# A change to a kernel

A Trainium2 kernel in raw Bass. Each change is traced through the code before it is run; then its result is given, and at the end why.

## The inputs

From the reference program:

~~~python
D_MODEL = 1024
BATCH = 1
SEQ = 512
DEPTH = 2
DEC_BATCH = 8
DEC_SEQ = 8
PAST_LEN = 4096
PAGE_SIZE = 128
N_META = 16
H_RET = 4
DK_RET = 128
DV_RET = 128
H_HGRN = 4
DK_HGRN = 128
DV_HGRN = 128
D_RET = H_RET * DV_RET
D_HGRN = H_HGRN * DV_HGRN
D_IN_AB = 2 * H_RET * DK_RET + 2 * D_RET + 2 * H_HGRN * DK_HGRN + 2 * D_HGRN
D_MIX_AB = D_RET + D_HGRN
RET_CHUNK = 128
HGRN_CHUNK = 16
ROPE_BASE = 10000.0
D_RNN = 1024
N_LRU_BLOCKS = 8
LRU_BLOCK = D_RNN // N_LRU_BLOCKS
CONV_W_LRU = 4
LRU_C = 8.0
D_FF = 2816
CONV_W_FFN = 3
LN_EPS = 1e-5
DEEPNORM_ALPHA = (2.0 * DEPTH) ** 0.25
DEEPNORM_BETA = (8.0 * DEPTH) ** -0.25
kernel_name = 'hybrid_retention_hgrn2_rglru_convffn_step'
~~~

The reference program's inputs, by name, type and shape:

~~~text
x_prompt: float32 [1, 512, 1024]
x_sample: float32 [8, 8, 1024]
state_ret: float32 [8, 4, 128, 128]
state_hgrn: float32 [8, 4, 128, 128]
state_rglru_h: float32 [8, 1024]
state_rglru_conv: float32 [8, 3, 1024]
state_ffn_conv: float32 [2, 8, 2, 2816]
meta_tokens: float32 [16, 1024]
w_in_ab: float32 [1024, 4096]
w_out_ab: float32 [1024, 1024]
hgrn_lb_logits: float32 [3, 512]
hgrn_norm_w: float32 [128]
w_in_c: float32 [1024, 2048]
conv_w_c: float32 [4, 1024]
conv_b_c: float32 [1024]
w_gate_a: float32 [8, 128, 128]
b_gate_a: float32 [1024]
w_gate_x: float32 [8, 128, 128]
b_gate_x: float32 [1024]
lru_lambda: float32 [1024]
w_out_c: float32 [1024, 1024]
ln_mix_g: float32 [2, 1024]
ln_mix_b: float32 [2, 1024]
ln_ffn_g: float32 [2, 1024]
ln_ffn_b: float32 [2, 1024]
w_ffn_up: float32 [2, 1024, 5632]
ffn_conv_w: float32 [2, 3, 2816]
ffn_conv_b: float32 [2, 2816]
w_ffn_down: float32 [2, 2816, 1024]
~~~

## The kernel

This version passes the check below. Parts that the changes do not touch are left out, as marked.

~~~python
from contextlib import ExitStack
import numpy as np
import concourse.bass as bass
from concourse import mybir
F32 = mybir.dt.float32
F32R = mybir.dt.float32r
BF16 = mybir.dt.bfloat16
I8 = mybir.dt.int8
ALU = mybir.AluOpType
ACT = mybir.ActivationFunctionType
P = 128
D = 1024
KT = D // P
META, SEQ, NB, NS = 16, 512, 8, 8
NP = META + SEQ
T = NP + NB * NS
HT = T // 2
BLK = NP // P
TAIL = T - BLK * P
TP = NP - BLK * P
HEADS = 4
# ... lines 22 to 28 stand in the diff
LEVELS = [1, 2, 4, 8, 16, 32, 64]
CW = 4
FW = 3
LU = CW - 1 + NP + NB * (NS + CW - 1)
FU = FW - 1 + NP + NB * (NS + FW - 1)
SCRW = 624
PARTS = 4
U_OUTAB = PARTS * 2 * HEADS
U_FFN0 = U_OUTAB + KT
N_FFN = 2 * FT + KT * len(GROUPS)
U_RNN = U_FFN0 + N_FFN
# ... lines 40 to 46 stand in the diff
    order, first = [], 0
    for g, n in enumerate(GROUPS):
        for j in range(first, first + n):
            if j < SINGLE:
                order += [("u", j, g, first), ("v", j, g, first)]
            elif j % 2 == 0:
                order += [("a", j, g, first), ("b", j + 1, g, first), ("p", j, g, first), ("q", j + 1, g, first)]
        for m in range(KT):
# ... lines 55 to 64 left out
FFN = ffn_order()
# ... lines 66 to 96 left out
IN_X = {end - 3 + i: KT - 4 + 2 * i for end in (U_FFN0, U_RNN, U_FFN1) for i in range(2)}
SLOTS = 4
def kind_of(u):
    for base in (U_FFN0, U_FFN1):
        if base <= u < base + N_FFN:
            return FFN[u - base][0]
# ... lines 103 to 105 left out
def weights_at(u):
    for first in (U_FFN0, U_RNN, U_FFN1):
# ... lines 108 to 110 left out
THIRD = [end + 2 for end in (U_FFN0, U_RNN, U_FFN1)]
FOURTH = {U_FFN0 + 3: 0, U_FFN1 + 3: 2}
DEAD = META - 4
def off(u):
    if u < U_RNN or (u < U_OUTC and MIXER[u - U_RNN][0] == "r"):
        return 0
    return META if u >= U_FFN1 and FFN[min(u, U_ALL - 1) - U_FFN1][0] == "d" else DEAD
def wid(u):
    return (T - off(u)) // 2
HALF = KT * P // 2
PRODUCTS = 7
STREAM = [(u, i) for u in range(U_ALL) for i in range(1 if single(u) else 2)]
INDEX = {place: n for n, place in enumerate(STREAM)}
PLACES = [(u, i) for u, i in STREAM if u not in IN_X]
# ... lines 125 to 131 stand in the diff
def transfers(u, i):
    return 1 if single(u) or second(u) else 2
def made(u, i=0):
    return INDEX[u, i] - 1
LOADED = {}
for _n, (_u, _i) in enumerate(STREAM):
    _before = STREAM[_n - RAWS] if _n >= RAWS else None
    LOADED[_u, _i] = (LOADED[_before] if _before else 0) + (16 * transfers(_u, _i) if _n >= 2 else 0)
def slot(u, i=0):
    return PLACE_OF[u, i] % SLOTS
def unit_tiles(u):
    for base in (U_FFN0, U_FFN1):
        if base <= u < base + N_FFN and FFN[u - base][0] == "d":
            return GROUPS[FFN[u - base][2]]
    return KT
# ... lines 147 to 158 left out
PARAM, NPARAM = layout([
    ("ln_mix_g", 2 * KT), ("ln_mix_b", 2 * KT), ("ln_ffn_g", 2 * KT), ("ln_ffn_b", 2 * KT),
    ("conv_w_c", CW * KT), ("conv_b_c", KT), ("b_gate_a", KT), ("b_gate_x", KT), ("lru_lambda", KT),
    ("ffn_conv_w", 2 * FW * FT), ("ffn_conv_b", 2 * FT), ("lb", 3 * HEADS), ("norm_w", 1),
    ("h0", KT * NB), ("lconv0", KT * NB * (CW - 1)), ("fconv0", 2 * FT * NB * (FW - 1)),
])
SMALL, NSMALL = layout([
    ("h_p", KT), ("h_s", KT * NB), ("lc_p", KT * (CW - 1)), ("lc_s", KT * NB * (CW - 1)),
    ("fc_p", 2 * FT * (FW - 1)), ("fc_s", 2 * FT * NB * (FW - 1)),
])
PLACE = [0, 2, 1, 3]
# ... lines 170 to 173 left out
def constants():
# ... lines 175 to 179 left out
    put("mean_d", np.full((P, P), 1.0 / D))
    put("mean_h", np.full((P, P), 1.0 / P))
    half = P // 2
# ... lines 183 to 191 left out
    off = np.where(tail < TP, tail, (tail - TP) % NS)
# ... lines 193 to 195 left out
    for g in gamma:
        full = np.where(i[None, :] >= i[:, None], g ** np.maximum(i[None, :] - i[:, None], 0.0), 0.0) * scale
        part = np.zeros((P, TAIL))
        ok = (seq[None, :] == seq[:, None]) & (off[None, :] >= off[:, None])
        part[:TAIL] = np.where(ok, g ** np.maximum(off[None, :] - off[:, None], 0.0), 0.0) * scale
        dm += [full, full[::-1, ::-1], part]
        wq.append(np.tile(np.concatenate([g ** (i + 1.0), g ** (P - i * 1.0), g ** (off + 1.0)]), (P, 1)))
# ... lines 203 to 205 left out
        col[:TAIL, 2] = g ** (length - 1.0 - off) * scale
# ... lines 207 to 214 left out
    put("eps", np.full((P, 1), EPS))
# ... lines 216 to 228 left out
def trunk(nc, xT, xP, weights, gates, params, consts, tables, s_ret, s_hgrn, yT, ret_out, hgrn_out, small_out):
    with ExitStack() as ctx:
# ... lines 231 to 235 left out
        whi = sb("whi", [P, SLOTS, KT * P], F32R)
# ... lines 237 to 239 left out
        hhi = sb("hhi", [P, KT, T], F32R)
        hlo = sb("hlo", [P, KT, T], F32R)
        at_stage = schedule()
        Y = sb("Y", [P, KT, T])
        scratch_at = nc.sbuf_base
        S = sb("S", [P, 13, SCRW])
# ... lines 246 to 250 left out
        W_SUMS = nc.dram_tensor("weight_sums", (len(PAIRS), P, 4 * HALF), F32, kind="Internal").ap()
# ... lines 252 to 261 left out
        GW = S0[:].rearrange("p a b c -> p (a b c)")
        PS = ctx.enter_context(nc.psum_tensor("PS", [P, 8, 512], F32))
        acc = [PS[:, 0:2, :], PS[:, 2:4, :]]
        SC = PS[:, 4:6, :].rearrange("p a b -> p (a b)")
        OT = PS[:, 6:8, :].rearrange("p a b -> p (a b)")
        SO = PS[:, 7, P:3 * P].rearrange("p (a b) -> p a b", a=2)
# ... lines 268 to 285 left out
        w_first = [[sem(f"weights{i}_half{j}_loaded") for j in range(2)] for i in range(2)]
        w_first_hi, w_first_lo = sem("first_weights_hi"), sem("first_weights_lo")
        w_hi, w_lo = sem("weights_hi"), sem("weights_lo")
        full = [sem("acc0_full"), sem("acc1_full")]
        free = [sem("acc0_free"), sem("acc1_free")]
# ... lines 291 to 311 left out
        u_sb, conv, gel, hmul, h_hi, h_lo = (sem("u_in_sbuf"), sem("conv_done"), sem("gelu_done"), sem("h_ready"),
                                             sem("h_hi_ready"), sem("h_lo_ready"))
        sq_ok, sums, ln_ps, var, ln_r, ln_c, ln_x = (
# ... lines 315 to 322 left out
        w_sums = [sem(f"weight_sums_of_group{i}") for i in range(2 * (len(GROUPS) - 1))]
# ... lines 324 to 326 left out
        xt_sum, xt_hi, xt_lo = sem("input_sums_made"), sem("input_sums_hi"), sem("input_sums_lo")
# ... lines 328 to 335 left out
        def steps(eng, chain):
            count = {}
            def done(ins, signal=None, value=None):
                s = chain if signal is None else signal
                count[id(s)] = count.get(id(s), 0) + 1
                ins.then_inc(s, 1)
                eng.wait_ge(s, value or count[id(s)])
            return done
        def high(u, i=0):
            if u in IN_X:
                return xhi[:, IN_X[u]:IN_X[u] + 2, :].rearrange("p a b -> p (a b)")[:, 0:KT * P]
            return whi[:, slot(u, i), :]
        def low(u, i=0):
            if u in IN_X:
                return xlo[:, IN_X[u]:IN_X[u] + 2, :].rearrange("p a b -> p (a b)")[:, 0:KT * P]
            return wlo[:, slot(u, i), :]
# ... lines 352 to 355 left out
        def slot_used(eng, u):
            eng.wait_ge(full[u % 2], u // 2 + 1)
        def place_used(eng, place):
# ... lines 359 to 363 left out
            else:
                b = second(u)
                eng.wait_ge(prod, PRODUCTS * PAIRS.index(u - b) + (2, 4, 6, 7)[2 * b + i])
        def weights_ready(eng, u, i=0):
            if u < 2:
                eng.wait_ge(w_first_lo, 3 + u)
            else:
                eng.wait_ge(w_lo, made(u, i))
        def width(u, i):
            return HALF if second(u) and i else unit_tiles(u) * P
        def raw_of(u, i=0):
            return raw[:, INDEX[u, i] % RAWS, 0:width(u, i)]
        def pair_place(ua, i):
            return (ua + i // 4, i // 2 % 2), slice(i % 2 * HALF, i % 2 * HALF + HALF)
# ... lines 378 to 385 left out
        def span(half, at=0):
            w = (T - at) // 2
            return slice(at + half * w, at + half * w + w)
        R_F, R_HQ, R_HG = 0, 1, 2
        R_K, R_KS, R_Q, R_QS, R_RG = 3, 4, 5, 6, 7
        KL, QR, G, HAT, HO, HSQ, VT, RAT, RO, RSQ, KK = range(11)
# ... lines 392 to 418 left out
        def in_two(base, other, dims):
            return bass.AP(tensor=S, offset=base.offset,
                           ap=[list(base.ap[0]), [other.offset - base.offset, 2]] + dims)
# ... lines 422 to 426 left out
        def _(sp):
            lb_at, lb_n = PARAM["lb"]
            for k in range(KT):
                load_x(sp, k)
            sp.dma_start(lbl, params[:, lb_at:lb_at + lb_n]).then_inc(lb_loaded, 16)
            for k in (6, 7):
                sp.wait_ge(x_loaded[k], 16)
            def load_weights(u, i):
                at = INDEX[u, i]
                if at >= RAWS:
                    weights_ready(sp, *STREAM[at - RAWS])
                to, loaded = raw[:, at % RAWS, :], w_raw[at % RAWS]
                first, last = slice(0, HALF), slice(HALF, 2 * HALF)
                if single(u):
                    n = unit_tiles(u) * P
# ... lines 442 to 448 stand in the diff
                    else:
                        sp.dma_start(to, W_SUMS[n, :, 2 * HALF:]).then_inc(loaded, 16)
                elif i:
                    sp.dma_start(to[:, first], W_SUMS[n, :, HALF:2 * HALF]).then_inc(loaded, 16)
                    sp.dma_start(to[:, last], weights[u, :, last]).then_inc(loaded, 16)
                else:
                    sp.dma_start(to[:, first], weights[u, :, first]).then_inc(loaded, 16)
                    sp.dma_start(to[:, last], W_SUMS[n, :, first]).then_inc(loaded, 16)
            for u, i in STREAM[2:]:
                if u == 4:
                    sp.dma_start(M[:], tables).then_inc(tables_loaded, 16)
# ... lines 460 to 462 left out
                if u == 4:
                    sp.dma_start(CH[:], consts[:, NKEPT:]).then_inc(consts_loaded, 16)
                    sp.dma_start(C[:], consts[:, 0:NKEPT]).then_inc(consts_loaded, 16)
                    sp.dma_start(W[:], params).then_inc(loaded, 16)
                for at, n_heads, rows in ((U_OUTAB + 2, 2 * HEADS - 1, (R_F, R_HQ, R_HG)),
                                          (U_OUTAB + 5, 2 * HEADS, (R_K, R_KS, R_Q, R_QS, R_RG))):
                    if u == at:
                        sp.wait_ge(mix_hi, n_heads)
                        for k in rows:
                            sp.dma_start(Y[:, k, :], xT[k * P:k * P + P, :]).then_inc(x_loaded[k], 16)
                if u == U_RNN - 1:
                    sp.wait_ge(prod, PRODUCTS * PER_LAYER)
                    sp.dma_start(GW, gates).then_inc(gw_loaded, 16)
            for half in range(2):
                for n, m in enumerate(STORED[half]):
                    if half and m == KT - 1:
                        sp.wait_ge(last_row, 1)
                    else:
                        sp.wait_ge(ln_x, (3 * 2 + half) * KT + (ACT_ORDER.index(m) if half else n) + 1)
                    if half == n == 0:
                        sp.dma_start(small_out, small).then_inc(y_out, 16)
                    sp.dma_start(yT[m * P:m * P + P, span(half, META)], Y[:, m, span(half, META)]).then_inc(y_out, 16)
            sp.wait_ge(y_out, 16 * 2 * KT + 16)
        @block.gpsimd
        def _(pool):
# ... lines 488 to 490 left out
            def store_states(n):
                pool.wait_ge(st_new, n + 1)
                dst = hgrn_out if is_h(n) else ret_out
                pool.dma_start(dst[1:1 + NB, n // 2, :, :].rearrange("b d v -> d b v"),
                               S0[:, n % 2, :, :]).then_inc(st_out, 16)
                pool.dma_start(dst[0, n // 2, :, :], Sc[:, BLK + 1, :]).then_inc(st_out, 16)
            def clear_scores():
# ... lines 498 to 506 stand in the diff
                          "s2": sums[:, :, 2 * HALF:3 * HALF]}[source]
                if step:
                    pool.wait_ge(w_sums[group], 16 * step)
                dst = sums[:, :, to * HALF:to * HALF + HALF]
                if add:
                    pool.dma_start(dst, source, accum_op=ALU.add).then_inc(w_sums[group], 16)
                else:
                    pool.dma_start(dst, source).then_inc(w_sums[group], 16)
# ... lines 515 to 519 left out
            for n in range(2 * HEADS):
# ... lines 521 to 527 left out
                for group in range(2):
                    sum_step(group, n)
            pool.wait_ge(st_out, 32 * 2 * HEADS)
            def add_second_half(ln, i, of_square):
# ... lines 532 to 540 left out
                cols = span(1, off_ln(ln))
                pool.tensor_tensor(z[:, cols], z[:, cols], row[:, cols], ALU.add).then_inc(half_sums, 1)
            def low_row(ln, half, m):
                pool.wait_ge(x_hi, KT + ln * N_GROUPS + groups_done(half, m))
                cols = span(half, off_ln(ln))
                pool.tensor_tensor(xlo[:, m, cols], Y[:, m, cols],
                                   xhi[:, m, cols].bitcast(F32), ALU.subtract).then_inc(x_lo, 1)
            for ln in range(3):
# ... lines 549 to 555 left out
                low_row(ln, 0, 0)
                low_row(ln, 0, 1)
                add_second_half(ln, 1, False)
                add_second_half(ln, 1, True)
                low_row(ln, 0, 2)
                add_second_half(ln, 2, False)
                add_second_half(ln, 2, True)
                for m in range(3, KT):
# ... lines 564 to 572 stand in the diff
            cols = span(1, off_ln(3))
            pool.wait_ge(ln_ps, 8)
            pool.wait_ge(mu_copied, 1)
            for m in POOL_ROWS:
                pool.tensor_tensor(Y[:, m, cols], Y[:, m, cols], s(MU)[:, cols], ALU.subtract).then_inc(pool_row, 1)
            pool.wait_ge(r_copied, 1)
            for i, m in enumerate(POOL_ROWS):
                pool.wait_ge(pool_row, i + 1)
                pool.tensor_tensor(Y[:, m, cols], Y[:, m, cols], s(RSTD)[:, cols], ALU.mult).then_inc(pool_row, 1)
        @block.tensor
        def _(pe):
            def products(dst, wh, wl, h, lo, first, last, onto=False):
                pe.matmul(dst, wh, h, start=first, stop=False, skip_group_check=onto)
                pe.matmul(dst, wh, lo, start=False, stop=False, skip_group_check=onto)
                return pe.matmul(dst, wl, h, start=False, stop=last, skip_group_check=onto)
            def gemm(u, hi, lo, k_ready=None, k0=0, both=False, side=None, per=1):
                n = unit_tiles(u)
                for k in range(n):
                    if k_ready:
                        pe.wait_ge(k_ready, k0 + k // per + 1)
                    cols = slice(k * P, k * P + P)
                    for i in range(2 if both else 1):
                        a = acc_of(u + i)
                        if u == 0 and k % 4 == 0:
                            pe.wait_ge(w_first_lo, k // 2 + i + 1)
                        elif k == 0:
                            weights_ready(pe, u + i)
                        if k == 0 and u + i in FOURTH:
                            pe.wait_ge(ln_c, KT * (2 * FOURTH[u + i] + 2))
                        elif k == 0 and u + i >= 2:
                            pe.wait_ge(free[(u + i) % 2], (u + i) // 2)
                        for half in range(2):
                            t = span(half, off(u + i))
                            mm = products(a[:, half, 0:wid(u + i)], high(u + i)[:, cols], low(u + i)[:, cols],
                                          hi[:, k, t], lo[:, k, t], k == 0, k == n - 1)
                        if k == n - 1:
                            mm.then_inc(full[(u + i) % 2], 1)
                    if side:
# ... lines 611 to 616 stand in the diff
                if half == 0 and k == 0:
                    weights_ready(pe, u)
                    if norm is not None:
                        pe.wait_ge(ln_c, KT * (2 * norm + 1))
                    elif third is None:
                        pe.wait_ge(free[u % 2], u // 2)
                elif half and k == 0 and third is not None:
                    pe.wait_ge(y_half, 8 * third + 3 + u % 2)
                dst = acc_of(u)[:, half, 0:wid(u)] if third is None else PS[:, 5 + 2 * (u % 2), 0:wid(u)]
                t = span(half, off(u))
                mm = products(dst, high(u)[:, cols], low(u)[:, cols],
                              hi[:, k, t], lo[:, k, t], k == 0, k == n - 1)
                if k == n - 1 and half:
                    mm.then_inc(full[u % 2], 1)
                elif k == n - 1 and signal is not None:
                    mm.then_inc(signal, 1)
            def last_tiles(u, ln):
                n = unit_tiles(u)
                for half in range(2):
                    for i in range(4):
                        for k in range(n):
                            half_product(u + i, half, k, hhi, hlo, first_half, ln if i > 1 else None)
# ... lines 639 to 644 left out
            def first_tiles(u, ln):
                for half in range(2):
                    lags = LAGS if half == 0 else [0, 0]
                    for step in range(KT + max(lags)):
                        if step < KT:
                            pe.wait_ge(x_lo, KT * (1 + 2 * ln + half) + step + 1)
                        for i, lag in enumerate(lags):
                            if 0 <= step - lag < KT:
                                half_product(u + i, half, step - lag, xhi, xlo, None if i else opened)
                        if half == 0 and step == 2:
                            moments_of_second_half(ln, False)
                        elif half == 0 and step == 3:
# ... lines 657 to 662 left out
            def turn_keys(n):
# ... lines 664 to 670 left out
                for a, w in blocks():
                    mm = pe.transpose(SC[0:w, a:a + P], keys_row(n, a, a + w), const("ident"))
                mm.then_inc(kt_ps, 1)
            def turn_values(n):
# ... lines 675 to 678 left out
                for a, w in blocks():
                    mm = pe.transpose(OT[0:w, a:a + P], s(VT, a, a + w), const("ident"))
                mm.then_inc(vt_ps, 1)
            def diagonal(n):
# ... lines 683 to 685 left out
                for a, w in blocks():
                    mm = pe.matmul(OT[0:w, a:a + w], keys_row(n, a, a + w), Y[:, R_HQ, a:a + w], start=True, stop=True)
                mm.then_inc(sc_ps, 1)
            def level(n, i):
# ... lines 690 to 694 left out
                for c in range(BLK // 2):
                    queries = in_two(s(KL, ODD + c * P), s(QR, EVEN + c * P + sz), within)
                    out = bank[:, 0:2 * P].rearrange("p (e c w) -> p e c w", e=2, c=BLK // 2)[:, :, c, :]
                    mm = pe.matmul(out, s(KK, c * P, c * P + P), queries, start=True, stop=True)
                a, w = BLK * P, level_width(sz) - BLK * P
                if w:
                    mm = pe.matmul(bank[0:w, 2 * P:2 * P + w // 2], s(KL, a, a + w), right_half(QR, sz, a, a + w),
                                   start=True, stop=True)
                mm.then_inc(sc_ps, 1)
            def retention_scores(n):
                pe.wait_ge(st_new, n)
                for a, w in blocks():
                    mm = pe.matmul(OT[0:w, a:a + w], Y[:, R_K, a:a + w], Y[:, R_Q, a:a + w], start=True, stop=True)
                mm.then_inc(sc_ps, 1)
            def steps_of_states(n):
# ... lines 710 to 713 left out
                for b in range(BLK + 1):
                    w = P if b < BLK else TP
                    mm = pe.matmul(SC[:, b * P:b * P + P], kT[0:w, b, :], v[0:w, b, :], start=True, stop=True)
                mm.then_inc(ds_ps, 1)
                products_with_sample_states(n)
            def products_with_sample_states(n):
                pe.wait_ge(st_in[n % 2], 16 * (n // 2 + 1))
                for r in range(2):
                    for g in range(4):
                        c = NP + 32 * r
                        mm = pe.matmul(SO[32 * g:32 * g + 32, r, :], q_state(n, c, c + 32), S0[:, n % 2, 4 * r + g, :],
                                       start=True, stop=True, tile_position=(0, 32 * g))
                mm.then_inc(so_ps, 1)
            def outputs(n):
                v = V[:, n % 2, :, :]
                at = at_row(n)
                for b in range(BLK):
                    a = PLACE[b] * P
                    mm = pe.matmul(OT[:, a:a + P], v[:, PLACE[b], :], s(at, a, a + P), start=True, stop=(b == 0))
                    if b == 1:
                        pe.wait_ge(sc_ok, n + 1)
                    if b:
                        mm = pe.matmul(OT[:, a:a + P], Sc[:, b, :], q_state(n, a, a + P), start=False, stop=True)
# ... lines 737 to 743 left out
            def sample_steps(n):
# ... lines 745 to 748 left out
                for c in range(2):
                    mm = pe.matmul(OT[:, 512 * c:512 * c + 512], kT[0:TAIL, BLK, :],
                                   VX[0:TAIL, 4 * c:4 * c + 4, :].rearrange("p b v -> p (b v)"), start=True, stop=True)
                mm.then_inc(dx_ps, 1)
            def mean_of(row):
                for half in range(2):
                    mm = pe.matmul(PS[:, 4 + half, 0:HT], const("mean_h"), s(row, half * HT, half * HT + HT),
                                   start=True, stop=True)
                mm.then_inc(st_ps, 1)
# ... lines 758 to 781 left out
            def moments_of_first_half(ln):
                pe.wait_ge(sums, ln + 1)
                for i in range(2):
                    mm = pe.matmul(PS[:, 4 + 2 * i, 0:wid_ln(ln)], const("mean_d"), s(Z0 + i)[:, span(0, off_ln(ln))],
                                   start=True, stop=True)
                mm.then_inc(ln_ps, 1)
            def moments_of_second_half(ln, last):
                w, cols = wid_ln(ln), span(1, off_ln(ln))
                squares = SQ_BANK[ln][1]
                if ln < 3:
                    pe.wait_ge(last_sums, 2 * ln + 1 + last)
                    mm = pe.matmul(PS[:, squares if last else 5, 0:w], const("mean_d"), s(Z0 + last)[:, cols],
                                   start=True, stop=True)
                    if last:
                        mm.then_inc(ln_ps, 1)
                    return
                if not last:
                    pe.wait_ge(half_sums, 6 * ln + 5)
                    pe.matmul(PS[:, 5, 0:w], const("mean_d"), s(Z0)[:, cols], start=True, stop=False)
                    return
                pe.wait_ge(half_sums, 6 * ln + 6)
                pe.matmul(PS[:, squares, 0:w], const("mean_d"), s(Z1)[:, cols], start=True, stop=False)
                pe.wait_ge(y_half, 8 * ln + 8)
                pe.matmul(PS[:, 5, 0:w], const("mean_d"), Y[:, KT - 1, cols], start=False, stop=True)
                pe.wait_ge(sq_ok, (KT + 4) * ln + KT + 4)
                pe.matmul(PS[:, squares, 0:w], const("mean_d"), s(T1)[:, cols], start=False, stop=True).then_inc(ln_ps, 1)
            def pair_of_tiles(ua):
                n = PAIRS.index(ua)
                w, half = wid(ua), KT // 2
                parts = [span(0, off(ua)), span(1, off(ua))]
# ... lines 812 to 820 left out
                for i, (moving, bank) in enumerate(order):
                    if i == 0 and (kind_of(ua) == "p" or n % PER_LAYER == 0):
                        pe.wait_ge(free[ua % 2], ua // 2 - 1)
                        pe.wait_ge(free[(ua + 1) % 2], (ua + 1) // 2 - 1)
                    if i == 1 and n % PER_LAYER == 0:
                        pe.wait_ge(xt_lo, KT * (n // PER_LAYER + 1))
# ... lines 827 to 831 left out
                    if i % 2 == 0:
                        weights_ready(pe, *place)
                    for k in range(half):
                        cols = slice(k * P, k * P + P)
                        h, lo = moving(k)
                        mm = products(PS[:, bank, 0:w], high(*place)[:, which][:, cols], low(*place)[:, which][:, cols], h, lo,
                                      k == 0 and i < 4, k == half - 1, i >= 4)
                        if i == PRODUCTS - 1 and k < 2:
                            mm.then_inc(full[(ua + k) % 2], 1)
                    mm.then_inc(prod, 1)
            def ffn(layer):
                ub = U_FFN0 if layer == 0 else U_FFN1
                for i, (kind, j, g, first) in enumerate(FFN):
                    if kind in ("a", "p"):
                        pair_of_tiles(ub + i)
                    elif kind in ("b", "q"):
                        pass
                    elif i == N_FFN - 4:
# ... lines 850 to 857 stand in the diff
                        gemm(ub + i, xhi, xlo)
            pe.wait_ge(cleared, 1)
            for _ in range(4):
                pe.matmul(PS[:, 7, 0:HT], s(HAT, 0, P), s(HAT, 0, HT), start=True, stop=True)
            gemm(0, xhi, xlo, x_lo, 0, both=True, side=head_side)
            for u in range(2, U_OUTAB):
                gemm(u, xhi, xlo, side=head_side)
            gemm(U_OUTAB, hhi, hlo, mix_lo, 0, both=True, side=head_side)
            for m in range(2, KT - 4):
                gemm(U_OUTAB + m, hhi, hlo)
            last_tiles(U_OUTAB + KT - 4, 0)
            ffn(0)
            def gates(m):
                pe.wait_ge(xc_ok, m + 1)
                if m == 0:
                    pe.wait_ge(free[(U_RNN + 2) % 2], (U_RNN + 2) // 2 + 1)
                for g in range(2):
                    if m:
                        pe.wait_ge(gate_sb, 2 * m - 1 + g)
                    for half in range(2):
                        mm = pe.matmul(PS[:, 4 + 2 * g + half, 0:HT], GW[:, g * D + m * P:g * D + m * P + P],
                                       Y[:, m, half * HT:half * HT + HT], start=True, stop=True)
                    mm.then_inc(gate_ps, 1)
            first_tiles(U_RNN, 1)
            pe.wait_ge(gw_loaded, 16)
            for i in range(3, len(MIXER)):
                gemm(U_RNN + i, xhi, xlo)
                for m in GATES_AFTER.get(i, ()):
                    gates(m)
            gemm(U_OUTC, hhi, hlo, r_lo, 0, both=True, per=2)
            for m in range(2, KT - 4):
                gemm(U_OUTC + m, hhi, hlo)
# ... lines 890 to 892 left out
        def _(act):
            done = steps(act, act_s)
            def wait_full(u):
                act.wait_ge(full[u % 2], u // 2 + 1)
            def weights_hi(u, i=0):
# ... lines 898 to 906 left out
                act.activation(high(u, i)[:, 0:n], raw_of(u, i), ACT.Copy).then_inc(w_hi, 1)
            def first_hi(i, j):
                half = KT * P // 2
                cols = slice(j * half, j * half + half)
                act.wait_ge(w_first[i][j], 16)
                act.activation(whi[:, i, cols], raw[:, i, cols], ACT.Copy).then_inc(w_first_hi, 1)
            def evac_head(n, part):
                u = PARTS * n + part
                wait_full(u)
                a = acc[u % 2]
                f = free[u % 2]
# ... lines 918 to 978 left out
            def mixed(n):
                act.wait_ge(mixn, n + 1)
                done(act.activation(hhi[:, n, :], s(sq_row(n)), ACT.Copy), mix_hi)
# ... lines 982 to 1002 left out
            def squares(u, m):
                act.wait_ge(free[u % 2], u // 2 + 1)
                done(act.activation(s(T0 + m % 2, off(u)), Y[:, m, off(u):], ACT.Square), sq_ok)
            def layer_norm(ln, u):
# ... lines 1007 to 1013 left out
                def mean(half):
                    act.wait_ge(ln_ps, 2 * ln + half + 1)
                    done(act.activation(s(T1)[:, span(half, at)], PS[:, 4 + half, 0:w], ACT.Square), mu_sq)
                    if ln == 3 and half:
                        act.activation(s(MU)[:, span(half, at)], PS[:, 4 + half, 0:w], ACT.Copy).then_inc(mu_copied, 1)
                def root(half):
# ... lines 1020 to 1023 left out
                    if ln == 3 and half:
                        act.activation(s(RSTD)[:, span(half, at)], v, ACT.Exp, scale=-0.5).then_inc(r_copied, 1)
# ... lines 1026 to 1068 left out
                for m in ACT_ORDER:
                    if m in POOL_ROWS:
                        act.wait_ge(pool_row, len(POOL_ROWS) + POOL_ROWS.index(m) + 1)
                    else:
                        act.wait_ge(ln_c, 7 * KT + m + 1)
                    y = Y[:, m, span(1, at)]
                    done(act.activation(y, y, ACT.Identity, scale=par("ln_ffn_g", KT + m), bias=par("ln_ffn_b", KT + m)), ln_x)
            def ffn(layer):
                ub = U_FFN0 if layer == 0 else U_FFN1
                at, mid = off(ub), off(ub) + wid(ub)
                act.wait_ge(pads, 2 * layer + 1)
                def history(j):
                    jj = layer * FT + j
# ... lines 1082 to 1085 left out
                def first_tap(j):
                    jj = layer * FT + j
                    act.wait_ge(u_sb, layer * (FT + KT) + j + 1)
# ... lines 1089 to 1094 left out
                    done(act.activation(S[:, 2 + j % 2, at:FU - FW + 1], r[:, at:at + n], ACT.Identity,
                                        scale=par("ffn_conv_w", (layer * FW) * FT + j),
                                        bias=par("ffn_conv_b", layer * FT + j)), tapped)
                def smooth(j):
                    act.wait_ge(conv, layer * FT + j + 1)
                    row = S[:, 2 + j % 2, at:FU - FW + 1]
                    done(act.activation(row, row, ACT.Gelu_apprx_tanh), gel)
                def keep_product(n, i):
                    act.wait_ge(prod, PRODUCTS * n + i + 1)
                    w, kind = wid(ub), kind_of(PAIRS[n])
                    row, c, bank = {0: (0, 0, 0), 1: (0, 1, 1), 4: (1, 1, 0)}[i]
                    done(act.activation(columns_of(PAIR_ROWS[kind][row], w)[:, c, :], PS[:, BANKS[kind][bank], 0:w],
                                        ACT.Copy), p_kept)
                def high_of_h(j, first):
                    act.wait_ge(h_made, layer * (FT - SINGLE) + j - SINGLE + 1)
                    done(act.activation(hhi[:, j - first, at:], s(4 + j % 2, at), ACT.Copy), h_hi)
                def block_of_pairs(u, j, first):
                    n, follows = PAIRS.index(u), kind_of(u + 4) == "a"
# ... lines 1113 to 1115 left out
                    if n % PER_LAYER == 0:
# ... lines 1117 to 1144 left out
                def input_sums_hi(k):
                    w = wid(ub)
                    if layer == 0:
                        act.wait_ge(st_out, 32 * 2 * HEADS)
                    for r in range(2):
                        act.wait_ge(xt_sum, KT * layer + 2 * k + r + 1)
                        act.activation(XT[:, 2 * r:2 * r + 2, 0, k, 0:w], columns_of((KEPT, MORE)[r], w),
                                       ACT.Copy).then_inc(xt_hi, 1)
                for i, (kind, j, g, first) in enumerate(FFN):
                    u = ub + i
                    if kind == "a":
                        block_of_pairs(u, j, first)
                    if kind in ("a", "b", "p", "q"):
                        continue
                    if kind == "d" and g == len(GROUPS) - 1:
# ... lines 1160 to 1164 left out
                    jj = layer * FT + j
                    if kind == "u":
# ... lines 1167 to 1171 left out
                        smp = a[:, 1, NP - mid:wid(u)].rearrange("p (b s) -> p b s", b=NB)
# ... lines 1173 to 1178 left out
                        done(act.activation(r[:, FW - 1 + at:FW - 1 + mid], a[:, 0, 0:wid(u)], ACT.Copy))
                        wait_full(u)
                        done(act.activation(tail[:, :, FW - 1:], smp, ACT.Copy))
                        done(act.activation(r[:, FW - 1 + mid:FW - 1 + NP], a[:, 1, 0:NP - mid], ACT.Copy), u_sb,
                             layer * (FT + KT) + j + 1)
                        act.sem_inc(free[u % 2], 1)
                        done(act.activation(out_small("fc_p", jj * (FW - 1), FW - 1), r[:, NP:NP + FW - 1], ACT.Copy))
                        done(act.activation(batches(out_small("fc_s", jj * NB * (FW - 1), NB * (FW - 1))),
                                            tail[:, :, NS:], ACT.Copy))
                    elif kind == "v":
                        smooth(j)
                        if 1 <= j <= KT // 2:
                            input_sums_hi(j - 1)
# ... lines 1192 to 1198 stand in the diff
                            squares(u, j)
                layer_norm(2 * layer + 1, ub + N_FFN - 4)
            def split_x(k):
                act.wait_ge(x_loaded[k], 16)
                done(act.activation(xhi[:, k, :], Y[:, k, :], ACT.Copy), x_hi)
            act.preload_act_table_set("natural_log_exp_and_others")
            for j in range(2):
                for i in range(2):
                    cols = slice(j * HALF, j * HALF + HALF)
                    act.dma_start(raw[:, i, cols], weights[i, :, cols]).then_inc(w_first[i][j], 16)
# ... lines 1209 to 1245 left out
            def branch(u, m):
# ... lines 1247 to 1261 left out
                done(act.activation(r[:, n + HT:n + NP], a[:, 1, 0:NP - HT], ACT.Copy), u_sb, FT + m + 1)
                act.sem_inc(free[u % 2], 1)
# ... lines 1264 to 1279 left out
            def gelu(u, m):
# ... lines 1281 to 1283 left out
                done(act.activation(halves(pair(GEL, m % 2)[:, DEAD:]), acc[u % 2][:, :, 0:wid(u)], ACT.Gelu_apprx_tanh),
                     free[u % 2], u // 2 + 1)
            def mix_high(p):
                act.wait_ge(hmul, p + 1)
                done(act.activation(hhi[:, 2 * p:2 * p + 2, DEAD:], by_row(GEL)[:, :, DEAD:], ACT.Copy), r_hi)
            act.wait_ge(pads, 2)
            act.wait_ge(half_b, 1)
            for i, (kind, m) in enumerate(MIXER):
# ... lines 1292 to 1305 left out
                if kind == "r":
# ... lines 1307 to 1318 left out
        def _(dve):
            done = steps(dve, dve_s)
            tt, ts, stt = dve.tensor_tensor, dve.tensor_scalar, dve.scalar_tensor_tensor
            def wait_full(u):
                dve.wait_ge(full[u % 2], u // 2 + 1)
            def free_of(u):
                dve.wait_ge(free[u % 2], u // 2 + 1)
            def weights_lo(u, i=0):
# ... lines 1327 to 1330 left out
                tt(low(u, i)[:, 0:n], raw_of(u, i), high(u, i)[:, 0:n].bitcast(F32), ALU.subtract).then_inc(w_lo, 1)
            def first_lo(i, j):
                half = KT * P // 2
                cols = slice(j * half, j * half + half)
                dve.wait_ge(w_first_hi, 2 * j + i + 1)
                tt(wlo[:, i, cols], raw[:, i, cols], whi[:, i, cols].bitcast(F32), ALU.subtract).then_inc(w_first_lo, 1)
# ... lines 1337 to 1492 left out
            def add_square(ln, m, cols=None):
                cols = cols or slice(off_ln(ln), T)
# ... lines 1495 to 1527 left out
            def layer_norm(u, ln, from_x):
                which, layer = ("ffn" if ln % 2 else "mix"), ln // 2
                w, at = wid_ln(ln), off_ln(ln)
                def add_half(i, half):
# ... lines 1532 to 1546 left out
                    if half:
                        dve.sem_inc(free[(u + i) % 2], 1)
# ... lines 1549 to 1552 left out
                def last_sum(of_square):
                    cols = span(1, at)
# ... lines 1555 to 1630 left out
            def ffn(layer):
                ub = U_FFN0 if layer == 0 else U_FFN1
# ... lines 1633 to 1637 left out
                def input_sums(k):
                    dve.wait_ge(ln_x, (4 * layer + 2) * KT)
                    x = [[Y[:, KT // 2 * low_rows + k, span(t, at)] for t in range(2)] for low_rows in range(2)]
                    (t1, t2), (t3, t4) = ([columns_of(row, w)[:, c, :] for c in range(2)] for row in (KEPT, MORE))
                    done(tt(t1, x[0][0], x[0][1], ALU.subtract))
                    done(stt(t2, t1, -1.0, x[1][1], ALU.mult, ALU.subtract), xt_sum)
                    done(tt(t3, x[1][1], x[0][1], ALU.subtract))
                    done(stt(t4, t2, -1.0, x[1][0], ALU.mult, ALU.subtract), xt_sum)
                def input_sums_lo(k):
                    if layer == 0:
                        dve.wait_ge(st_out, 32 * 2 * HEADS)
                    for r in range(2):
                        dve.wait_ge(xt_hi, KT * layer + 2 * k + r + 1)
                        done(tt(XT[:, 2 * r:2 * r + 2, 1, k, 0:w], columns_of((KEPT, MORE)[r], w),
                                XT[:, 2 * r:2 * r + 2, 0, k, 0:w].bitcast(F32), ALU.subtract), xt_lo)
                def pair_rows(n, j, i):
                    ua, kind = PAIRS[n], kind_of(PAIRS[n])
                    dve.wait_ge(prod, PRODUCTS * n + i + 1)
                    dve.wait_ge(p_kept, 3 * n + (2 if i < 4 else 3))
                    kept, (more, d) = columns_of(PAIR_ROWS[kind][0], w), (
                        columns_of(PAIR_ROWS[kind][1], w)[:, c, :] for c in range(2))
                    b, c, e = (PS[:, BANKS[kind][q], 0:w] for q in (1, 2, 3))
                    of_u = kind == "a"
                    cuts = [slice(0, NP - mid), slice(NP - mid, w)] if of_u else [slice(0, w)]
# ... lines 1662 to 1675 left out
                    elif i == 4:
                        dve.sem_inc(free[ua % 2], 1)
                        for h, out in enumerate(rows(j + 1, 1)):
                            done(stt(out, part(d, h), -1.0, part(more, h), ALU.mult, ALU.subtract))
                    elif i == 5:
                        for h, out in enumerate(rows(j, 1)):
                            done(tt(out, part(d, h), part(b, h), ALU.add), u_sb if h else None,
                                 layer * (FT + KT) + j + 1 if h else None)
                    else:
                        done(stt(rows(j + 1, 0)[0], d, -1.0, c, ALU.mult, ALU.subtract), u_sb if of_u else None,
                             layer * (FT + KT) + j + 2 if of_u else None)
                        dve.sem_inc(c_done, 1)
                        dve.sem_inc(free[(ua + 1) % 2], 1)
                def gated_row(j):
                    dve.wait_ge(gel, layer * FT + j + 1)
# ... lines 1691 to 1694 left out
                def low_of_h(j, first):
                    dve.wait_ge(h_hi, hb + j + 1)
                    done(tt(hlo[:, j - first, at:], s(4 + j % 2, at), hhi[:, j - first, at:].bitcast(F32), ALU.subtract),
                         h_lo)
                def block_of_pairs(u, j, first):
                    n, follows = PAIRS.index(u), kind_of(u + 4) == "a"
# ... lines 1701 to 1733 left out
                def later_taps(j):
                    dve.wait_ge(tapped, layer * (FT - SINGLE) + j - SINGLE + 1)
                    r, y = S[:, j % 2, at:], S[:, 2 + j % 2, at:FU - FW + 1]
                    m = FU - FW + 1 - at
                    for q in range(1, FW):
                        done(stt(y, r[:, q:q + m], par("ffn_conv_w", (layer * FW + q) * FT + j), y,
                                 ALU.mult, ALU.add), conv if q == FW - 1 else None)
                for i, (kind, j, g, first) in enumerate(FFN):
                    u = ub + i
                    jj = layer * FT + j
                    if kind == "a":
                        block_of_pairs(u, j, first)
                    elif kind == "u":
                        for v in weights_at(u):
                            weights_lo(*v)
                        u_n = layer * (FT + KT) + j
# ... lines 1750 to 1752 left out
                        done(ts(y, r[:, 0:n], par("ffn_conv_w", (layer * FW) * FT + j),
                                par("ffn_conv_b", layer * FT + j), ALU.mult, ALU.add))
                        for q in range(1, FW):
                            done(stt(y, r[:, q:q + n], par("ffn_conv_w", (layer * FW + q) * FT + j), y,
                                     ALU.mult, ALU.add), conv if q == FW - 1 else None)
                    elif kind == "v":
                        for v in weights_at(u):
                            weights_lo(*v)
                        if 1 <= j <= KT // 2:
                            input_sums_lo(j - 1)
# ... lines 1763 to 1766 left out
                        done(tt(ht[:, at:mid], a[:, 0, 0:wid(u)], y[:, at:mid], ALU.mult))
                        done(tt(ht[:, mid:NP], a[:, 1, 0:NP - mid], y[:, mid:NP], ALU.mult))
                        yt = y[:, NP + FW - 1:FU].rearrange("p (b s) -> p b s", b=NB)[:, :, 0:NS]
                        done(tt(batches(ht[:, NP:T]), a[:, 1, NP - mid:wid(u)].rearrange("p (b s) -> p b s", b=NB), yt,
                                ALU.mult), free[u % 2], u // 2 + 1)
                        dve.wait_ge(h_hi, hb + j + 1)
                        done(tt(hlo[:, j - first, at:], s(4 + j % 2, at), hhi[:, j - first, at:].bitcast(F32), ALU.subtract),
# ... lines 1774 to 1780 stand in the diff
            def lambda_rows():
                dve.wait_ge(lam_a, 1)
                e, z, z2, q = (lam[:, i * KT:i * KT + KT] for i in (0, 2, 3, 4))
                done(ts(z2, e, 2.0, None, ALU.add))
                done(dve.reciprocal(z, z2))
                done(tt(z, z, e, ALU.mult))
                done(tt(z2, z, z, ALU.mult))
# ... lines 1788 to 1843 left out
            def convolve(m):
                dve.wait_ge(u_sb, FT + m + 1)
# ... lines 1846 to 1864 left out
            first = slice(NP, T, NS)
# ... lines 1866 to 1882 left out
            def gated(p):
                for m in (2 * p, 2 * p + 1):
                    free_of(U_RNN + MIXER.index(("g", m)))
                live = by_row(GEL)[:, :, DEAD:]
                done(tt(live, by_row(SCAN)[:, :, DEAD:], live, ALU.mult), hmul)
            def mix_low(p):
                dve.wait_ge(r_hi, p + 1)
                two = slice(2 * p, 2 * p + 2)
                done(tt(hlo[:, two, DEAD:], by_row(GEL)[:, :, DEAD:], hhi[:, two, DEAD:].bitcast(F32), ALU.subtract), r_lo)
# ... lines 1892 to 1941 left out
        for kind, j, g, first in FFN:
# ... lines 1943 to 1952 left out
    for kind, m in MIXER:
# ... lines 1954 to 2003 left out
~~~

## The check

Each version is built for the chip and then run in the instruction-level simulator with its race detector on. The run must end, and the outputs must be finite and agree with the reference within bounds. A version can fail by a data race, a semaphore race, a deadlock, NaN or inf, wrong values, a read of memory that it has not written, or a refusal by the build. The simulator fills memory that was never written with NaN and refuses most reads of bytes that still belong to an earlier tile.

## Change 1, to the kernel above

~~~diff
--- before.py
+++ after.py
@@ -22,7 +22,7 @@
 PAST = 4096
 DFF = 2816
 FT = DFF // P
-GROUPS = [6, 8, 8]
+GROUPS = [4, 4, 6, 8]
 ALPHA = float((2.0 * 2) ** 0.25)
 EPS = 1e-5
 LRU_C = 8.0
@@ -40,7 +40,7 @@
 U_OUTC = U_RNN + 2 * KT
 U_FFN1 = U_OUTC + KT
 U_ALL = U_FFN1 + N_FFN
-SINGLE = 6
+SINGLE = 4
 SUM_STEPS = [(0, "a21", False), (1, "a11", False), (0, "a22", True), (1, "a21", True),
              (2, "s1", False), (2, "a11", True), (3, "s2", False), (3, "a12", True)]
 def ffn_order():
@@ -125,7 +125,8 @@
 PLACE_OF = {place: n for n, place in enumerate(PLACES)}
 PAIRS = [u for u in range(U_ALL) if kind_of(u) in ("a", "p")]
 PER_LAYER = len(PAIRS) // 2
-PER_GROUP = PER_LAYER // (len(GROUPS) - 1)
+GROUP_OF = [layer * (len(GROUPS) - 1) + FFN[u - base][2] - 1 for layer, base in enumerate((U_FFN0, U_FFN1))
+            for u in PAIRS if base <= u < base + N_FFN]
 RAWS = 4
 def second(u):
     return kind_of(u) in ("b", "q")
@@ -442,7 +443,7 @@
                     sp.dma_start(to[:, 0:n], weights[u, :, 0:n]).then_inc(loaded, 16)
                     return
                 n = PAIRS.index(u - second(u))
-                sp.wait_ge(w_sums[n // PER_GROUP], 16 * len(SUM_STEPS))
+                sp.wait_ge(w_sums[GROUP_OF[n]], 16 * len(SUM_STEPS))
                 if second(u):
                     if i:
                         sp.dma_start(to[:, first], weights[u, :, last]).then_inc(loaded, 16)
@@ -498,9 +499,9 @@
                 pool.memset(s(HAT), 0.0).then_inc(cleared, 1)
             def sum_step(group, step):
                 first, last = slice(0, HALF), slice(HALF, 2 * HALF)
-                n = group * PER_GROUP
-                units = weights[PAIRS[n]:PAIRS[n] + 2 * PER_GROUP].rearrange("(n t) p c -> t p n c", t=2)
-                sums = W_SUMS[n:n + PER_GROUP].rearrange("n p c -> p n c")
+                n, count = GROUP_OF.index(group), GROUP_OF.count(group)
+                units = weights[PAIRS[n]:PAIRS[n] + 2 * count].rearrange("(n t) p c -> t p n c", t=2)
+                sums = W_SUMS[n:n + count].rearrange("n p c -> p n c")
                 to, source, add = SUM_STEPS[step]
                 source = {"a11": units[0][:, :, first], "a12": units[0][:, :, last], "a21": units[1][:, :, first],
                           "a22": units[1][:, :, last], "s1": sums[:, :, 0:HALF],
@@ -564,9 +565,9 @@
                     low_row(ln, 0, m)
                 for m in range(KT):
                     low_row(ln, 1, m)
-                if ln:
+                for group in ((2,), (3,), (4, 5))[ln]:
                     for step in range(len(SUM_STEPS)):
-                        sum_step(1 + ln, step)
+                        sum_step(group, step)
             for i in range(3):
                 for of_square in (False, True):
                     add_second_half(3, i, of_square)
@@ -611,6 +612,22 @@
                         side(u, k)
                         if both:
                             side(u + 1, k)
+            def two_down_tiles(u, late, k0):
+                n = unit_tiles(u)
+                for ks in (range(n - late), range(n - late, n)):
+                    for i in range(2):
+                        for k in ks:
+                            pe.wait_ge(h_lo, k0 + k + 1)
+                            cols = slice(k * P, k * P + P)
+                            if k == 0:
+                                weights_ready(pe, u + i)
+                                pe.wait_ge(free[(u + i) % 2], (u + i) // 2)
+                            for half in range(2):
+                                t = span(half, off(u + i))
+                                mm = products(acc[(u + i) % 2][:, half, 0:wid(u + i)], high(u + i)[:, cols],
+                                              low(u + i)[:, cols], hhi[:, k, t], hlo[:, k, t], k == 0, k == n - 1)
+                            if k == n - 1:
+                                mm.then_inc(full[(u + i) % 2], 1)
             def half_product(u, half, k, hi, lo, signal=None, third=None, norm=None):
                 n = unit_tiles(u)
                 cols = slice(k * P, k * P + P)
@@ -850,8 +867,11 @@
                         last_tiles(ub + i, 2 * layer + 1)
                     elif i > N_FFN - 4:
                         pass
+                    elif kind == "d" and j == 0:
+                        two_down_tiles(ub + i, 2 if g else 1, FT * layer + first)
                     elif kind == "d":
-                        gemm(ub + i, hhi, hlo, h_lo, FT * layer + first)
+                        if j > 1:
+                            gemm(ub + i, hhi, hlo)
                     elif i == 0:
                         first_tiles(ub, 2 * layer)
                     elif i > 1 and ub + i not in THIRD:
@@ -1192,7 +1212,9 @@
                         act.wait_ge(free[u % 2], u // 2 + 1)
                         done(act.activation(hhi[:, j - first, at:], s(4 + j % 2, at), ACT.Copy), h_hi)
                     else:
-                        if layer == 0 and g == 0 and j == 0:
+                        if g == 0 and j == 0:
+                            input_sums_hi(KT // 2 - 1)
+                        if layer == 0 and g == 1 and j == 0:
                             done(act.activation(lam[:, 0:KT], par("lru_lambda", 0, KT), ACT.Abs))
                             done(act.activation(lam[:, 0:KT], lam[:, 0:KT], ACT.Exp, scale=-1.0), lam_a)
                         if g == len(GROUPS) - 1 and j < KT - 4:
@@ -1774,7 +1796,11 @@
                              h_lo)
                     elif kind == "d":
                         add_tile(u, j, g == 0, 2 * layer + 1 if g == len(GROUPS) - 1 else None)
-                        if layer == 0 and g == 0 and j == 0:
+                        if g == 0 and j == 0:
+                            input_sums(KT // 2 - 1)
+                        elif g == 0 and j == 1:
+                            input_sums_lo(KT // 2 - 1)
+                        if layer == 0 and g == 1 and j == 0:
                             lambda_rows()
                     if kind == "u" and 1 <= j <= KT // 2:
                         input_sums(j - 1)
~~~

### Trace

1. The diff, in order:
   - `GROUPS = [4, 4, 6, 8]`: group sizes, `N_FFN`, the unit numbers inside and after the first FFN, and the count of `w_sums` semaphores.
   - `SINGLE = 4`: tiles 0..3 are single, 4..21 are paired.
   - `GROUP_OF` replaces `PER_GROUP`.
   - SP: waits on `w_sums[GROUP_OF[n]]`.
   - `sum_step`: per-group `n, count`.
   - Pool `ln` loop: which group is summed after which norm.
   - `two_down_tiles`: a new PE loop over two down units; banks 0–3, `h_lo`, `free`, `full`.
   - PE `ffn`: d0 and d1 go to it; later d units use `gemm` without `h_lo`.
   - ACT: `input_sums_hi(3)` at the first d of group 0; `lam` rows moved to group 1.
   - DVE: `input_sums(3)` after d0, `input_sums_lo(3)` after d1; `lambda_rows` moved.

2. Counts. 4+4+6+8 = 22 = `FT`. `N_FFN` = 44 + 8·4 = 76. In `ffn_order`, 4 singles give 8 units and 9 tile pairs give 36, so 44, plus 32 d units: 76. With `U_OUTAB` = 32: `U_FFN0` = 40, `U_RNN` = 116, `U_OUTC` = 132, `U_FFN1` = 140, `U_ALL` = 216. All are even, so bank parity `u % 2` holds. Group starts 4, 8 and 14 are even, so `j % 2 == 0` never splits a pair over two groups.

3. `GROUP_OF`. Each pair of tiles yields an "a" and a "p" entry: 4, 6 and 8 entries for g = 1, 2, 3, so `PER_LAYER` = 18. The list is 0×4, 1×6, 2×8, 3×4, 4×6, 5×8. `w_sums` has 2·3 = 6 entries, indices 0..5. `PAIRS` and `FFN` are defined above its line. In bounds.

4. `sum_step`. For group 1: n = 4, count = 6, units `PAIRS[4]` to +12. Units of one group's pairs run a,b,p,q,a,b,p,q without a gap, so `(n t)` with t=2 gives firsts and seconds. `sums` takes rows 4..9. Group 2 starts at 10 with 8 rows, group 5 at 28 with 8, ending at 36 = `len(PAIRS)`. The largest transfer is 8 rows, as in the earlier grouping. Accumulating steps wait `16 * step` on their own group's semaphore; this meets the Trainium skill's DMA warning that an accumulate beside another access of its bytes loses writes unless the earlier DMA's semaphore is awaited.

5. Is every group summed before it is wanted? The head loop runs `sum_step(group, n)` for group 0 and 1, n = 0..7, eight steps each. Then ln 0 does 2, ln 1 does 3, ln 2 does 4 and 5: all six, once each. Group 2 (layer 0, g=3) is issued after the norm ahead of layer 0's FFN. Group 3 follows ln 1, and groups 4 and 5 follow ln 2, ahead of layer 1's FFN. SP waits for 128 of the right semaphore. No Pool step waits on something that a summed weight must first produce: `sum_step` waits only on its own `w_sums`. Closed against deadlock.

6. `two_down_tiles`, g = 0: n = 4, late = 1. Order: d0 k=0,1,2; d1 k=0,1,2; d0 k=3; d1 k=3. In layer 0, d0 = 48 and d1 = 49. At k=0 the waits are `free[0] >= 24` and `free[1] >= 24`. Unit 47 (v of j=3) is odd, and its `free` comes from DVE's `tt(batches(...), free[u % 2], u // 2 + 1)` = 24, before `hlo` of j=3. So PE's first pass needs only earlier work. g = 1: n=4, late=2, ks 0,1 then 2,3. g = 3: n=8, ks 0..5 then 6,7. k=0 always falls in the first pass, so start and waits are hit once; k = n-1 falls in the second, so `full` is incremented once per unit, d0 before d1.

7. Does interleaving two open groups spoil accumulation? d0 sits in `acc[0]` (banks 0,1) and d1 in `acc[1]` (banks 2,3), each half in its own bank. The Trainium skill (PSUM) says `first_mm` clears bits of its own 2 KiB bank in the written quadrants, so d1's start leaves d0's bits alone. Half width is at most 592/2 = 296 columns, within a bank.

8. Does d1, now starting before the last `h_lo`, enter banks still read after a pair? For p at n, `free[ua % 2]` rises at i == 4 and `free[(ua + 1) % 2]` in the final `else` (i = 6), after `p_kept` 3n+3 has been awaited. d1 = ua+3 has the parity of ua+1, so it waits until the last product rows are formed. d0 waits on exactly what `gemm` waited on at k=0. No new PSUM access escapes a wait.

9. Can d1's weights deadlock, since d0 now finishes only after d1's first pass? `weights_ready(pe, u + i)` needs `w_lo` of d1. Slots go round four places, so d1's place holds a unit two or more back, already multiplied. The body of `weights_at` and where `add_tile` sits relative to `weights_lo` are left out. DVE's printed v branch calls `weights_lo` first; if one step ahead were the rule, ACT at d0 would have to produce d1 before its new wait. That order lies in lines 1160–1164, unseen. No printed line makes d1's weights depend on d0's `full`.

10. Later d units call `gemm(ub + i, hhi, hlo)` with no `h_lo` wait. PE has already waited `h_lo >= k0 + n` in d1's last k, and its stream is in program order. In the last group, j = 2,3 go through `gemm` and i = 72 = `N_FFN - 4` through `last_tiles`; j = 1 is skipped because d0's call covers it. All eight d units are made once.

11. Input sums. u and v cover j = 1..3, so k = 0..2; the new calls give k = 3. DVE at d0: `add_tile` (Y row 0), then `input_sums(3)` reads Y rows 3 and 7. Does group 0's residual update change them first? Tiles d3 and d7 come later in DVE's order, and `done` waits for completion. Values are intact.

12. Hand-over for k = 3: `xt_sum` reaches 8, ACT waits 7 and 8, raises `xt_hi` to 8, DVE's `input_sums_lo(3)` waits 7, 8 and raises `xt_lo` to 8. PE waits `KT * 1` = 8 at i == 1; layer 1 wants 16. ACT at d0 waits for DVE, which waits `full` of d0; neither waits on ACT's later steps except for weights, as in step 9. KEPT and MORE are overwritten only after `input_sums_lo(2)` at v of j=3.

13. Could `keep_product` of the first pair overwrite KEPT while DVE still reads it? Product 0 does not wait on `xt_lo`. But PE waits `free[ua % 2] >= ua // 2 - 1`, which for ua = 56 is 27: unit 52 (d4) freed. DVE frees d4 after finishing `input_sums_lo(3)` at d1. Ordered whatever the row numbers.

14. `hhi` rows 0..3 rewritten by group 1: the h row needs `prod` of pairs that PE issues after d7, and the Trainium skill (TensorE) states matmuls start and complete in program order. So d7's reads have ended. ACT's wait on `h_made` counts `FT - SINGLE` = 18 rows a layer.

15. `lam`: ACT and DVE move to the same place (layer 0, g = 1, j = 0), still paired through `lam_a`; its use is in the RNN layer, later. SP's `PRODUCTS * PER_LAYER` = 126 before `GW` is loaded matches 18·7.

16. Weighing: no certain fault was found. The riskiest new access is DVE's and ACT's k = 3 input sum, moved among the d units; `free[ua % 2] >= ua // 2 - 1` and `xt_lo >= KT` close it. What remains is a deadlock over d1's weights in unseen lines, and hidden code tied to the old grouping. The forecast is a pass.

Verdict before the run: it passes the check (chance of passing: 78 in 100).

### Result

The version passed the check.

## Why change 1 passed

A near version failed with a data race:

~~~text
RaceCondition: Single-core race (core 0)
WRITE(whi) without proper synchronization with prior op READ(whi) which is PE instruction #2789, but this WRITE is only synchronized with PE instructions through #2784.
Prior Instruction I-4311 :  PE Matmult out=[dt.float32@PS_set+1536:[[4096, 128], [1, 296]]] in=[dt.float32r@xlo_set+296:[[4736, 128], [1, 296]], dt.float32r@whi_set+3072:[[4096, 128], [1, 128]]] start_tensor_calc=False stop_tensor_calc=False tile_size=(128, 128) tile_position=(0, 0) 
[cut]
~~~

From that version to this one:

~~~diff
--- before.py
+++ after.py
@@ -23,5 +23,5 @@
 DFF = 2816
 FT = DFF // P
-GROUPS = [4, 6, 6, 6]
+GROUPS = [4, 4, 6, 8]
 ALPHA = float((2.0 * 2) ** 0.25)
 EPS = 1e-5
@@ -126,5 +126,6 @@
 PAIRS = [u for u in range(U_ALL) if kind_of(u) in ("a", "p")]
 PER_LAYER = len(PAIRS) // 2
-PER_GROUP = PER_LAYER // (len(GROUPS) - 1)
+GROUP_OF = [layer * (len(GROUPS) - 1) + FFN[u - base][2] - 1 for layer, base in enumerate((U_FFN0, U_FFN1))
+            for u in PAIRS if base <= u < base + N_FFN]
 RAWS = 4
 def second(u):
@@ -443,5 +444,5 @@
                     return
                 n = PAIRS.index(u - second(u))
-                sp.wait_ge(w_sums[n // PER_GROUP], 16 * len(SUM_STEPS))
+                sp.wait_ge(w_sums[GROUP_OF[n]], 16 * len(SUM_STEPS))
                 if second(u):
                     if i:
@@ -499,7 +500,7 @@
             def sum_step(group, step):
                 first, last = slice(0, HALF), slice(HALF, 2 * HALF)
-                n = group * PER_GROUP
-                units = weights[PAIRS[n]:PAIRS[n] + 2 * PER_GROUP].rearrange("(n t) p c -> t p n c", t=2)
-                sums = W_SUMS[n:n + PER_GROUP].rearrange("n p c -> p n c")
+                n, count = GROUP_OF.index(group), GROUP_OF.count(group)
+                units = weights[PAIRS[n]:PAIRS[n] + 2 * count].rearrange("(n t) p c -> t p n c", t=2)
+                sums = W_SUMS[n:n + count].rearrange("n p c -> p n c")
                 to, source, add = SUM_STEPS[step]
                 source = {"a11": units[0][:, :, first], "a12": units[0][:, :, last], "a21": units[1][:, :, first],
@@ -869,6 +870,7 @@
                     elif kind == "d" and j == 0:
                         two_down_tiles(ub + i, 2 if g else 1, FT * layer + first)
-                    elif kind == "d" and j > 1:
-                        gemm(ub + i, hhi, hlo)
+                    elif kind == "d":
+                        if j > 1:
+                            gemm(ub + i, hhi, hlo)
                     elif i == 0:
                         first_tiles(ub, 2 * layer)
~~~

The place most easily broken is PE's dispatch of the second down tile. `two_down_tiles` already multiplies d0 and d1, so j = 1 must emit nothing. Here `elif kind == "d":` catches every remaining down unit and the inner `if j > 1:` skips j = 1.

In the near version the test was `elif kind == "d" and j > 1:`. A d unit with j = 1 failed it and fell through the chain to `elif i > 1 and ub + i not in THIRD`, whose body is `gemm(ub + i, xhi, xlo)`. d1 was thus multiplied again, with x as moving operand.

The message shows that second multiplication: `xlo` as moving operand, output at 1536 = 3·512, bank 3, the second half of `acc[1]`, and `whi_set+3072` = slot 3. Group 0's d1 in layer 0 is unit 49; leaving out units 37 and 38 (`IN_X`) and taking one place per unit, its place is 47, and 47 % 4 = 3. Likely #2784 is the last matmul of `two_down_tiles`, whose `full` releases the slot; #2789 is then the fifth matmul of the stray `gemm`, the second `whi` read of its second half.

The rule comes from the code and the message: the slot's next writer is ordered only after the first `full`. The other hunks regroup consistently; both group lists total 22.

The trace in hindsight. The forecast was right. Step 10 decided it: "j = 1 is skipped because d0's call covers it", which is exactly what the near version got wrong, though step 16 ranked the k = 3 input sums as riskiest. No step's conclusion is false, but step 5's "No Pool step waits on something that a summed weight must first produce" is too wide: Pool's `low_row` at ln 1 waits for rows that layer 0's FFN makes with groups 0 to 2, and what keeps this safe is that Pool issues those three groups earlier. Recounted: `N_FFN` = 44 + 32 = 76; `GROUP_OF` counts 4, 6, 8 per layer; `xt_lo` reaches 8; unit 52 gives 52 // 2 + 1 = 27. Step 9 rested on left-out lines (`weights_at`, the ACT down branch); the pass settles that doubt for the simulator. Steps 5, 8 and 12 lean on partly hidden DVE and Pool lines. Nothing about the chip is settled by the run.

To carry over. When one branch of an elif chain takes over work for two units, check that the second unit is caught and emits nothing, rather than failing its condition and falling into a later branch that multiplies it again after its slot is released.
